# A change to a kernel

A Trainium2 kernel in raw Bass for eight cores. Each change is traced through the code before it is run; then its result is given, and at the end why.

## The inputs

From the reference program:

~~~python
D_MODEL = 2048
BATCH = 4
SEQ = 4096
DEPTH = 2
N_MIXERS = 2
N_MLA_LAYERS = (DEPTH + 1) // 2
N_CONV_LAYERS = DEPTH // 2
MLA_HEADS = 16
QK_NOPE_DIM = 128
QK_ROPE_DIM = 64
V_HEAD_DIM = 128
Q_LORA_RANK = 512
KV_LORA_RANK = 512
MLA_LATENT_DIM = Q_LORA_RANK + KV_LORA_RANK + QK_ROPE_DIM
ROPE_THETA = 10000.0
CONV_WIDTH = 3
D_FF = 4 * D_MODEL
Q_BLOCK = 128
NORM_EPS = 1e-6
N_MOD = 6
kernel_name = "hybrid_mla_shortconv_adaln_sandwich"
def setup_inputs(seed: int = 0) -> dict:
    key = jax.random.key(seed)
    ks = jax.random.split(key, 20)
    f32 = jnp.float32
    def nrm(k, shape, fan_in, mult=1.0):
        return jax.random.normal(k, shape, f32) * (mult * fan_in ** -0.5)
    x = jax.random.normal(ks[0], (BATCH, SEQ, D_MODEL), f32)
    c = jax.random.normal(ks[1], (BATCH, D_MODEL), f32)
    offsets = jax.random.randint(ks[2], (BATCH, 1), 0, 1024, dtype=jnp.int32)
    positions = jnp.arange(SEQ, dtype=jnp.int32)[None, :] + offsets
    w_mod = nrm(ks[3], (DEPTH, D_MODEL, N_MOD * D_MODEL), D_MODEL, 0.5)
    b_mod = 0.02 * jax.random.normal(ks[4], (DEPTH, N_MOD * D_MODEL), f32)
    norm_g = 1.0 + 0.05 * jax.random.normal(ks[5], (DEPTH, 4, D_MODEL), f32)
    mla_w_in = nrm(ks[6], (N_MLA_LAYERS, D_MODEL, MLA_LATENT_DIM), D_MODEL)
    mla_g_q = 1.0 + 0.05 * jax.random.normal(ks[7], (N_MLA_LAYERS, Q_LORA_RANK), f32)
    mla_g_kv = 1.0 + 0.05 * jax.random.normal(ks[8], (N_MLA_LAYERS, KV_LORA_RANK), f32)
    mla_w_uq = nrm(ks[9], (N_MLA_LAYERS, Q_LORA_RANK, MLA_HEADS, QK_NOPE_DIM + QK_ROPE_DIM), Q_LORA_RANK)
    mla_w_ukv = nrm(ks[10], (N_MLA_LAYERS, KV_LORA_RANK, MLA_HEADS, QK_NOPE_DIM + V_HEAD_DIM), KV_LORA_RANK)
    mla_w_o = nrm(ks[11], (N_MLA_LAYERS, MLA_HEADS * V_HEAD_DIM, D_MODEL), MLA_HEADS * V_HEAD_DIM)
    conv_w_in = nrm(ks[12], (N_CONV_LAYERS, D_MODEL, 3 * D_MODEL), D_MODEL)
    conv_w = nrm(ks[13], (N_CONV_LAYERS, CONV_WIDTH, D_MODEL), CONV_WIDTH)
    conv_w_out = nrm(ks[14], (N_CONV_LAYERS, D_MODEL, D_MODEL), D_MODEL)
    mlp_w_up = nrm(ks[15], (DEPTH, D_MODEL, D_FF), D_MODEL)
    mlp_w_down = nrm(ks[16], (DEPTH, D_FF, D_MODEL), D_FF)
    return {"x": x, "c": c, "positions": positions, "w_mod": w_mod, "b_mod": b_mod,
            "norm_g": norm_g, "mla_w_in": mla_w_in, "mla_g_q": mla_g_q, "mla_g_kv": mla_g_kv,
            "mla_w_uq": mla_w_uq, "mla_w_ukv": mla_w_ukv, "mla_w_o": mla_w_o,
            "conv_w_in": conv_w_in, "conv_w": conv_w, "conv_w_out": conv_w_out,
            "mlp_w_up": mlp_w_up, "mlp_w_down": mlp_w_down}
~~~

## The kernel

This version passes the check below. Parts that the changes do not touch are left out, as marked.

~~~python
import math
from contextlib import ExitStack
import numpy as np
import concourse.bass as bass
import concourse.mybir as mybir
from concourse.bass_utils import run_bass_kernel_spmd
F32 = mybir.dt.float32
BF16 = mybir.dt.bfloat16
I32 = mybir.dt.int32
AF = mybir.ActivationFunctionType
ALU = mybir.AluOpType
D = 2048
SEQ = 4096
NH = 16
EPS = 1e-6
SCALE = (128 + 64) ** -0.5
NEG = -30000.0
TW = 1028
ENGS = ("pe", "act", "dve", "pool", "sp")
DMA_POOL = 16
SEM_ROT = 30000
N_ROT = 3
class Buf:
    __slots__ = ("name", "w", "r", "dead")
    def __init__(self, name=""):
        self.name = name
        self.w = None
        self.r = []
        self.dead = False
class Op:
    __slots__ = ("eng", "fn", "deps", "dma", "sem", "val", "signal", "prev")
    def __init__(self, eng, fn, dma):
        self.eng = eng
        self.fn = fn
        self.deps = []
        self.dma = dma
        self.sem = None
        self.val = 0
        self.signal = dma
        self.prev = None
class Ctx:
    def __init__(self, nc, stack):
        self.nc = nc
        self.cnt_sems = {e: [stack.enter_context(nc.semaphore(f"c_{e}_{i}")) for i in range(N_ROT)]
                         for e in ("pe", "act", "dve", "pool")}
        self.cnt = {e: 0 for e in ENGS}
        self.dma_sems = {e: [stack.enter_context(nc.semaphore(f"d_{e}_{i}")) for i in range(DMA_POOL)]
                         for e in ("sp", "pool", "act")}
        self.dma_i = {e: 0 for e in ENGS}
        self.dma_last = {e: {} for e in ENGS}
class Prog:
    def __init__(self, ctx):
        self.ctx = ctx
        self.q = {e: [] for e in ENGS}
    def op(self, eng, name, reads, writes, *a, dma=False, **kw):
        o = Op(eng, (name, a, kw), dma)
        deps = []
# ... lines 58 to 83 left out
        return o
    def dma(self, eng, out, in_, reads=(), writes=(), **kw):
        return self.op(eng, "dma_start", reads, writes, dma=True, out=out, in_=in_, **kw)
    def mm(self, out, lhsT, rhs, start, stop, reads, writes, **kw):
        return self.op("pe", "matmul", reads, writes, out, lhsT=lhsT, rhs=rhs, start=start, stop=stop, **kw)
    def act(self, out, in_, func, reads, writes, **kw):
        return self.op("act", "activation", reads, writes, out=out, in_=in_, func=func, **kw)
    def acopy(self, out, in_, reads, writes):
        return self.op("act", "copy", reads, writes, out=out, in_=in_)
    def vcopy(self, out, in_, reads, writes):
        return self.op("dve", "tensor_copy", reads, writes, out=out, in_=in_)
    def tt(self, out, in0, in1, op, reads, writes, eng="dve"):
        return self.op(eng, "tensor_tensor", reads, writes, out=out, in0=in0, in1=in1, op=op)
    def ts(self, out, in0, s1, op0, reads, writes, s2=None, op1=None):
        kw = {} if op1 is None else {"op1": op1}
        return self.op("dve", "tensor_scalar", reads, writes, out=out, in0=in0, scalar1=s1, scalar2=s2, op0=op0, **kw)
    def stt(self, out, in0, s, in1, op0, op1, reads, writes):
        return self.op("dve", "scalar_tensor_tensor", reads, writes, out=out, in0=in0, scalar=s, in1=in1,
                       op0=op0, op1=op1)
# ... lines 103 to 123 left out
            def wait(sem, val):
                k = id(sem)
                if waited.get(k, 0) >= val:
                    return
                waited[k] = val
                eng.wait_ge(sem, val)
# ... lines 130 to 163 left out
class Tile:
    def __init__(self, handle, bufs):
        self.h = handle
        self.b = bufs
    def __getitem__(self, k):
        return self.h[k]
class Mem:
    def __init__(self, nc):
        self.nc = nc
        self.live = []
        self.n = 0
    def new(self, name, off, shape, dt, nb=1):
        size = (4 if dt in (F32, I32) else 2)
        for s in shape[1:]:
            size *= s
        assert off >= 16512 and off + size <= 229344 and off % 4 == 0, (name, off, size)
        assert size % nb == 0
        part = size // nb
        bufs = []
        gone = []
        for i in range(nb):
            lo, hi = off + i * part, off + (i + 1) * part
            b = Buf(f"{name}.{i}")
            seen = {}
            for ent in self.live:
                if ent[0] < hi and lo < ent[1]:
                    old = ent[2]
                    for o in ([old.w] if old.w is not None else []) + old.r:
                        seen[id(o)] = o
                    gone.append(ent)
            last = {}
            for o in seen.values():
                if o.dma:
                    b.r.append(o)
                else:
                    last.setdefault(o.eng, []).append(o)
            for os in last.values():
                b.r.extend(os)
            bufs.append(b)
        end = off + size
        for ent in gone:
            ent[2].dead = True
        left = []
        for lo, hi, b in self.live:
            if lo < end and off < hi:
                if lo < off:
                    left.append((lo, off, b))
                if hi > end:
                    left.append((end, hi, b))
            else:
                left.append((lo, hi, b))
        self.live = left
        for i, b in enumerate(bufs):
            self.live.append((off + i * part, off + (i + 1) * part, b))
        self.n += 1
        h = self.nc.alloc_sbuf_tensor_at(f"{name}_{self.n}", list(shape), dt, offset=off)
        return Tile(h, bufs)
    def split(self, tile, n):
        old, = tile.b
        lo, hi = [ent[:2] for ent in self.live if ent[2] is old][0]
        self.live = [ent for ent in self.live if ent[2] is not old]
        tile.b = [Buf(f"{old.name}/{k}") for k in range(n)]
        for b in tile.b:
            b.r = list(old.r)
            self.live.append((lo, hi, b))
def view(ap, dims):
    return bass.AP(ap.tensor, ap.offset, [list(ap.ap[0])] + [list(d) for d in dims])
def build(stop_after=99):
    nc = bass.Bass("TRN2", target_bir_lowering=False)
    def din(name, shape, dt=F32):
        return nc.dram_tensor(name, list(shape), dt, kind="ExternalInput")
# ... lines 235 to 256 left out
    out = nc.dram_tensor("out", [2, 16, 128, 2, 512], F32, kind="ExternalOutput")
    xrA = nc.dram_tensor("xrA", [2, 16, 128, TW], F32, kind="Internal")
    xrB = nc.dram_tensor("xrB", [2, 16, 128, TW], F32, kind="Internal")
    xrC = nc.dram_tensor("xrC", [2, 16, 128, 1024], F32, kind="Internal")
    yd = nc.dram_tensor("yd", [16, 128, TW], F32, kind="Internal")
    wob = nc.dram_tensor("wob", [16, 128, 16, 128], BF16, kind="Internal")
    oTd = nc.dram_tensor("oTd", [16, 128, 2, 512], BF16, kind="Internal")
    with ExitStack() as top:
        ctx = Ctx(nc, top)
        ps = top.enter_context(nc.psum_tensor("ps", [128, 8, 512], F32))
        PB = [Buf(f"ps{i}") for i in range(8)]
        P = Prog(ctx)
        M = Mem(nc)
        c0 = [16512]
        def const(name, shape, dt, nb=1):
            size = (4 if dt in (F32, I32) else 2)
            for s in shape[1:]:
                size *= s
            t = M.new(name, c0[0], shape, dt, nb)
            c0[0] += (size + 31) // 32 * 32
            assert c0[0] <= 22656
            return t
# ... lines 279 to 283 left out
        onesD = const("onesD", [128, 128], F32)
# ... lines 285 to 290 left out
        vec = const("vec", [128, 12, 16], F32, 12)
# ... lines 292 to 300 left out
        KB, HF, INVF, SHF = (cst[:, k:k + 1] for k in range(4))
# ... lines 302 to 311 left out
        def mod_load(i, v, kc, slot):
            P.dma("pool", slot[:], w_mod.ap()[i, kc * 128:(kc + 1) * 128, v * D:(v + 1) * D], writes=slot.b)
        def mod_mm(kc, slot, bank):
            for j in range(16):
                P.mm(ps[:, bank, 2 * j:2 * j + 2], slot[:, j * 128:(j + 1) * 128], chl[:, kc, :], kc == 0 and j == 0,
                     kc == 15, slot.b + chl.b, [PB[bank]], skip_group_check=True)
# ... lines 318 to 371 left out
        for kc in range(16):
# ... lines 373 to 376 left out
        for kc in range(16):
# ... lines 378 to 383 left out
        def prep_steps(b):
# ... lines 385 to 389 left out
            X = xh[b % 2]
            def load(kp):
                src = (xo if own else xp).ap()[s, :, 2 * kp:2 * kp + 2, :]
                t = xpc[kp % 4]
                P.dma("sp", t[:, :, 0:w], src, writes=t.b)
# ... lines 395 to 412 left out
            P.tt(accx[:, 0, 0:w], accx[:, 0, 0:w], accx[:, 1, 0:w], ALU.add, accx.b, accx.b)
        def drain(g):
            for _ in g:
                pass
        def step(g):
            next(g, None)
        p67 = [PB[6], PB[7]]
        def rms(dst, src_ps, rd, wr):
            P.act(dst, src_ps, AF.Ln, rd + eps.b, wr, bias=eps[:])
            P.act(dst, dst, AF.Exp, wr, wr, scale=-0.5)
        def xsum(b):
            w2 = 257 if b % 2 == 0 else 256
            for hf in range(2):
                P.mm(ps[:, 6 + hf, 0:w2], onesD[:], accx[:, 0, hf * w2:(hf + 1) * w2], True, True,
                     accx.b + onesD.b, [PB[6 + hf]])
            t = rst[b % 2]
            rms(t[:, 0:2 * w2].rearrange("p (a n) -> p a n", a=2), ps[:, 6:8, 0:w2], p67, t.b)
        bank = [0]
        def unit_kv(b, m):
            p = bank[0]
            bank[0] = (p + 1) % 6
            o = 2 if b % 2 == 0 else 0
            X = xh[b % 2]
            for kc in range(16):
                P.mm(ps[:, p, :], w_in[:, kc, m * 128:(m + 1) * 128], X[:, kc, o:o + 512], kc == 0, kc == 15,
                     [w_in.b[kc // 4], X.b[kc]], [PB[p]])
            return p, rst[b % 2][:, o:o + 512]
        def unit_q(b, m):
            p = bank[0] = (bank[0] + 1) // 2 * 2 % 6
            bank[0] = (p + 2) % 6
            X = xh[b % 2]
            for kc in range(16):
                for hf in range(2):
                    P.mm(ps[:, p + hf, 0:257], w_in[:, kc, m * 128:(m + 1) * 128], X[:, kc, 257 * hf:257 * hf + 257],
                         kc == 0, kc == 15, [w_in.b[kc // 4], X.b[kc]], [PB[p + hf]])
            return p
        def lat_sq(j, v, vb, m, n):
            q = accl if j == 0 else sql[j % 2]
            P.act(q[:, 0:n], v, AF.Square, [vb] + blat.b, q.b, bias=blat[:, m:m + 1])
            P.act(v, v, AF.Identity, [vb] + bglat.b + glat.b, [vb], scale=glat[:, m:m + 1], bias=bglat[:, m:m + 1])
            if j > 0:
                P.tt(accl[:, 0:n], accl[:, 0:n], q[:, 0:n], ALU.add, accl.b + q.b, accl.b)
        def bias_lat():
            P.vcopy(bhl[:, 0, :], vec[:, 0, :], [vec.b[0]], bhl.b)
            P.tt(tmp16[:], vec[:, 0, :], bhl[:, 0, :], ALU.subtract, [vec.b[0]] + bhl.b, tmp16.b)
            P.vcopy(bhl[:, 1, :], tmp16[:], tmp16.b, bhl.b)
            for m in range(9):
                for kc in range(16):
                    P.mm(ps[:, 6, 2 * m:2 * m + 2], w_in[:, kc, m * 128:(m + 1) * 128],
                         bhl[:, :, kc], kc == 0, kc == 15, [w_in.b[kc // 4]] + bhl.b, [PB[6]])
            P.vcopy(blat[:], ps[:, 6, 0:18:2], [PB[6]], blat.b)
            P.tt(blat[:], blat[:], ps[:, 6, 1:18:2], ALU.add, [PB[6]] + blat.b, blat.b)
            P.tt(bglat[:], blat[:], glat[:], ALU.mult, blat.b + glat.b, bglat.b)
        drain(prep_steps(0))
        for kc in range(16):
# ... lines 468 to 470 left out
        def kv_chain(b):
            s = b // 2
            blk = 2 * s + (b % 2)
            def sums():
                P.mm(ps[:, 6, :], onesL[:], accl[:, 0:512], True, True, accl.b + onesL.b, [PB[6]])
                r = r2[rcount[0] % 2]
                rcount[0] += 1
                rms(r[:, 0:512], ps[:, 6, :], [PB[6]], r.b)
                for j in range(4):
                    P.tt(c_kvT[:, j, blk * 512:(blk + 1) * 512], vkv[:, j, :], r[:, 0:512], ALU.mult,
                         [vkv.b[j]] + r.b, [c_kvT.b[blk]])
            def rope():
                P.mm(ps[:, 7, :], fold[:], vr[:], True, True, fold.b + vr.b, [PB[7]])
                P.acopy(krT[:, blk * 512:(blk + 1) * 512], ps[:, 7, :], [PB[7]], [krT.b[blk]])
            return sums, rope
        def q_chain(b):
            s = b // 2
            def sums():
                for hf in range(2):
                    P.mm(ps[:, 6 + hf, 0:257], onesL[:], accl[:, 257 * hf:257 * hf + 257], True, True,
                         accl.b + onesL.b, [PB[6 + hf]])
                r = r2[rcount[0] % 2]
                rcount[0] += 1
                rms(r[:, 0:514].rearrange("p (a n) -> p a n", a=2), ps[:, 6:8, 0:257], p67, r.b)
                for j in range(4):
                    P.tt(cqT[:, j, s, :], vq[:, j, :], r[:, 0:514], ALU.mult, [vq.b[j]] + r.b, [cqT.b[j]])
            return sums
        def late_bias():
            nonlocal c_kvT, cqT, krT, sql, r2
            for kc in range(16):
                mod_mm(kc, mring[kc], 7)
            mod_vec(0, 0, 7)
            bias_lat()
            sql = [M.new("sql", 215840 + 2080 * k, [128, 516], F32) for k in range(2)]
            r2 = [M.new("r2", 222080 + 2080 * k, [128, 516], F32) for k in range(2)]
            c_kvT = M.new("c_kvT", 22656, [128, 4, SEQ], BF16)
            M.split(c_kvT, 8)
            cqT = M.new("cqT", 55424, [128, 4, 4, 514], BF16, 4)
            krT = M.new("krT", 71936, [128, SEQ], BF16, 8)
        def mms(b, u):
            return unit_kv(b, u) if u < 5 else (unit_q(b, u), None)
        def evac(b, u, p, rs):
            rb = rst[b % 2].b
            if u < 4:
                P.tt(vkv[:, u, :], ps[:, p, :], rs, ALU.mult, [PB[p]] + rb, [vkv.b[u]])
            elif u == 4:
                P.tt(vr[:], ps[:, p, :], rs, ALU.mult, [PB[p]] + rb, vr.b)
            else:
                P.tt(vq[:, u - 5, :].rearrange("p (a n) -> p a n", a=2), ps[:, p:p + 2, 0:257],
                     rst[b % 2][:, 0:514].rearrange("p (a n) -> p a n", a=2), ALU.mult,
                     [PB[p], PB[p + 1]] + rb, [vq.b[u - 5]])
        def lat(b, u):
            s = b // 2
            if u < 4:
                lat_sq(u, vkv[:, u, :], vkv.b[u], u, 512)
            elif u == 4:
                cs, cb = (CSq[:, s, 2:514], CSq.b[s]) if b % 2 == 0 else (CSo[:, s, :], CSo.b[s])
                P.stt(vr[:], vr[:], blat[:, 4:5], cs, ALU.add, ALU.mult, vr.b + blat.b + [cb], vr.b)
            else:
                lat_sq(u - 5, vq[:, u - 5, :], vq.b[u - 5], u, 514)
# ... lines 531 to 592 left out
        def load_wat(h):
            if wat[h % 2] is None:
                wat[h % 2] = M.new("wat", 211712 + 4096 * (h % 2), [128, 4, 512], BF16)
            t = wat[h % 2]
            P.dma("pool", t[:], wat_d.ap()[h], writes=t.b)
        fb = [0]
        def proj_atoms(h):
            k = h % 2
            W = wat[k]
# ... lines 602 to 652 left out
        PT = [M.new("PT", 219904 + 1024 * k, [128, 512], BF16) for k in range(4)]
# ... lines 654 to 659 left out
        def mod_atoms():
            for n, (i, v, kc) in enumerate(mjobs):
                while mpos[0] < min(len(mjobs), n + 8):
                    m = mpos[0]
                    mod_load(*mjobs[m], mr[m % 8])
                    mpos[0] += 1
                mod_mm(kc, mr[n % 8], 3)
                if kc == 15:
                    mod_vec(i, v, 3)
                yield
        mg = mod_atoms()
        ocount = [0]
        def o_evac(h, s, hf):
            i = ocount[0] % 2
            L, R, O = lst[i], lrc[i], osb[i]
            bk, c = 4 + hf, slice(2 * hf, 2 * hf + 2)
            o = ps[:, bk, 0:258].rearrange("p (t c) -> p t c", t=2)
            P.ts(L[:, c], o[:, :, 128], 1e-30, ALU.max, [PB[bk]], L.b)
            P.op("dve", "reciprocal", L.b, R.b, out=R[:, c], in_=L[:, c])
            P.tt(O[:, c, :], o[:, :, 0:128], view(R[:, c], [[1, 2], [0, 128]]), ALU.mult, [PB[bk]] + R.b, [O.b[hf]])
        def o_out(h, s, i):
            O = osb[i]
            b = 6 + fb[0] % 2
            fb[0] += 1
            for t in range(4):
                P.mm(ps[:, b, 128 * t:128 * t + 128], O[:, t, :], identb[:], True, True, [O.b[t // 2]] + identb.b, [PB[b]])
            if s < 2:
                P.acopy(oTg0[:, h, 514 * s + 2:514 * s + 514], ps[:, b, :], [PB[b]], [oTg0.b[h]])
            else:
                P.acopy(oTs[i][:], ps[:, b, :], [PB[b]], oTs[i].b)
                P.dma("act", oTd.ap()[h, :, s - 2, :], oTs[i][:], reads=oTs[i].b, writes=[BoTd[h]])
        hchunks = [c for c in range(32) if c // 4 != 6]
        def halo_atoms(h):
# ... lines 693 to 706 left out
            for i, c in enumerate(hchunks):
                P.mm(ps[:, b, 0:8], V[:, c, 0:128], ph[:, 8 * i:8 * i + 8], i == 0, i == 27, [V.b[c // 4]] + ph.b,
                     [PB[b]], skip_group_check=True)
                P.mm(ps[:, b, 8:16], oneb[:], ph[:, 8 * i:8 * i + 8], False, i == 27, oneb.b + ph.b,
                     [PB[b]], skip_group_check=True)
            P.ts(rc[:], ps[:, b, 8:16], 1e-30, ALU.max, [PB[b]], rc.b)
            P.op("dve", "reciprocal", rc.b, rc.b, out=rc[:], in_=rc[:])
            P.tt(oTh[:, h, :], ps[:, b, 0:8], rc[:], ALU.mult, [PB[b]] + rc.b, [oTh.b[h]])
            if h == NH - 1:
                for s in range(2):
# ... lines 717 to 719 left out
        for h in range(NH):
            for s in range(4):
                lst_ = [(8 * j + c, "f") for j in range(s) for c in range(8)]
                lst_ += [(8 * s + 4 + c, "o") for c in range(4)]
                lst_ += [(8 * s + c, c) for c in range(4)]
                for n_, (c, kind) in enumerate(lst_):
                    chunks.append((h, s, c, kind, n_ == 0))
        NCH = len(chunks)
        perh = NCH // NH
        def emit_S(n):
# ... lines 730 to 733 left out
            pt = PT[n % 4]
            j = kind if kind not in ("f", "o") else 0
            w = 512 - 128 * j
            own = kind not in ("f", "o")
            P.mm(ps[:, sb, 0:w], K[:, c * 128:(c + 1) * 128], qn[:, s, 2 + 128 * j:514], True, False,
                 [K.b[c // 4], qn.b[s]], [PB[sb]], skip_group_check=own)
            P.mm(ps[:, sb, 0:w], krT[:, c * 128:(c + 1) * 128], q2[:, s, 2 + 128 * j:514], False, True,
                 [krT.b[c // 4], q2.b[s]], [PB[sb]], skip_group_check=own)
            if own:
                P.mm(ps[:, sb, 0:128], identb[:], trib[:], False, True, identb.b + trib.b, [PB[sb]],
                     skip_group_check=True)
            bias = KB if kind == "o" else 0.0
            P.act(pt[:, 0:w], ps[:, sb, 0:w], AF.Exp, [PB[sb]] + (cst.b if kind == "o" else []), pt.b,
                  scale=SCALE, bias=bias)
        def emit_PV(n):
            h, s, c, kind, first = chunks[n]
            V = Vt[h % 2]
            pt = PT[n % 4]
            j = kind if kind not in ("f", "o") else 0
            for t in range(j, 4):
                bk, oc = 4 + t // 2, 129 * (t % 2)
                P.mm(ps[:, bk, oc:oc + 129], pt[:, 128 * (t - j):128 * (t - j) + 128], V[:, c, :],
                     first and t in (0, 2), t == kind, pt.b + [V.b[c // 4]], [PB[bk]], skip_group_check=True)
        emit_S(0)
        emit_S(1)
# ... lines 759 to 761 left out
        NATOM = 27
        for n in range(NCH):
            h, s, c, kind, first = chunks[n]
            nn = n % perh
            if nn == 40:
                P.dma("pool", wob.ap()[h], wo_d.ap()[h], writes=[Bwob[h]])
            if nn == 0:
                pgen = proj_atoms(h + 1) if h + 1 < NH else iter(())
# ... lines 770 to 773 left out
            if nn == perh - 2:
                drain(pgen)
            if n + 2 < NCH:
                emit_S(n + 2)
# ... lines 778 to 786 left out
            md += 160.5 / NCH
            if md >= 1.0 and not first:
                step(mg)
                md -= 1.0
            since = 0 if first else since + 1
            if pend is not None and since == 2:
                o_out(*pend)
                pend = None
# ... lines 795 to 801 left out
        o_out(*pend)
        drain(mg)
        units = [wob.ap()[dm] for dm in range(16)] * 2
        def mlp_units(l):
            u = []
            for q in range(4):
                u += [wup_d.ap()[l, q * 16 + f] for f in range(16)]
                u += [wdn_d.ap()[l, q, dm] for dm in range(16)]
            return u * 2
        conv_units = [wci_d.ap()[m, s_] for m in range(16) for s_ in (1, 2, 0)] + [wco_d.ap()[dm] for dm in range(16)]
        units += mlp_units(0) + conv_units * 2 + mlp_units(1)
        ring = [None] * 8
        NU = len(units)
        ui = [0, 0]
        def wload():
            i = ui[0]
            if i >= NU:
                return
            ui[0] += 1
            k = (i + 5) % 8
            if ring[k] is None:
                ring[k] = M.new("wr", 154240 + 4096 * k, [128, 16, 128], BF16)
            P.dma("pool", ring[k][:], units[i], reads=[Bwob[i % 16]] if i < 32 else [], writes=ring[k].b)
        def next_w():
            i = ui[1]
            ui[1] += 1
            while ui[0] < min(NU, i + 8):
                wload()
            return ring[(i + 5) % 8]
        T = [M.new("T", 187008 + 4128 * k, [128, TW], F32) for k in range(10)]
        rl, sq, sqd, a1, a2, xr_, hx = T[0:2], T[2], T[3], T[4:6], T[6], T[7:9], T[9]
        Y = [None]
        def newY(w):
            Y[0] = M.new("Y", 22656, [128, 16, w], F32, 16)
        A_OFF, B_OFF = 88448, 121344
        nset = [0]
        def mm_unit(W, rhs, rbufs, w):
            nb, nw = (4, 257) if w == TW else (2, 512)
            nsets = 8 // nb
            s0 = nb * (nset[0] % nsets)
            nset[0] += 1
            for kc in range(16):
                for j in range(nb):
                    P.mm(ps[:, s0 + j, 0:nw], W[:, kc, :], rhs(kc, j, nw), kc == 0, kc == 15, W.b + [rbufs[kc]],
                         [PB[s0 + j]])
            return ps[:, s0:s0 + nb, 0:nw], [PB[s0 + j] for j in range(nb)]
        def flat(ap, w):
            n = 4 if w == TW else 2
            return ap.rearrange("p (a n) -> p a n", a=n)
        def ysum(acc, w):
            nb, nw = (4, 257) if w == TW else (2, 512)
            s0 = nb * (nset[0] % (8 // nb))
            nset[0] += 1
            for j in range(nb):
                P.mm(ps[:, s0 + j, 0:nw], onesD[:], acc[:, j * nw:(j + 1) * nw], True, True, acc.b + onesD.b,
                     [PB[s0 + j]])
            rms(flat(acc[:, 0:w], w), ps[:, s0:s0 + nb, 0:nw], [PB[s0 + j] for j in range(nb)], acc.b)
        def sq_add(acc, dm, src, sbufs, scratch, w, eng="dve"):
            if dm == 0:
                P.act(acc[:, 0:w], src, AF.Square, sbufs, acc.b)
                return lambda: None
            P.act(scratch[:, 0:w], src, AF.Square, sbufs, scratch.b)
            return lambda: P.tt(acc[:, 0:w], acc[:, 0:w], scratch[:, 0:w], ALU.add, acc.b + scratch.b, acc.b, eng=eng)
        def post(g, gate, rstd, w, xsrc, xbufs, xdst, dbufs, from_yd=None, wx=None, need2=True):
            def load(dm):
                t = xr_[dm % 2]
                if wx is None:
                    P.dma("sp", t[:, 0:w], xsrc(dm), reads=xbufs(dm), writes=t.b)
                else:
                    P.dma("sp", t[:, 0:w].rearrange("p (a n) -> p a n", a=2), xsrc(dm), reads=xbufs(dm), writes=t.b)
            def yload(dm):
                t = hx
                P.dma("sp", t[:, 0:w], yd.ap()[dm, :, 0:w], reads=[from_yd[dm]], writes=t.b)
            load(0)
            if from_yd is not None:
                yload(0)
            prev = None
            for dm in range(16):
                if dm + 1 < 16:
                    load(dm + 1)
                x = xr_[dm % 2]
                if from_yd is None:
                    y, yb = Y[0][:, dm, 0:w], [Y[0].b[dm]]
                else:
                    y, yb = hx[:, 0:w], hx.b
                if prev is not None:
                    add = sq_add(a2, dm - 1, prev[0], prev[1], sq, w)
                P.stt(y, y, vec[:, gate, dm:dm + 1], rstd[:, 0:w], ALU.mult, ALU.mult, yb + [vec.b[gate]] + rstd.b, yb)
                if from_yd is None:
                    P.tt(y, y, x[:, 0:w], ALU.add, yb + x.b, yb)
                    src, sb_ = y, yb
                else:
                    P.tt(x[:, 0:w], y, x[:, 0:w], ALU.add, yb + x.b, x.b)
                    src, sb_ = x[:, 0:w], x.b
                    if dm + 1 < 16:
                        yload(dm + 1)
                if need2:
                    P.dma("sp", xdst(dm), src, reads=sb_, writes=dbufs(dm))
                else:
                    P.dma("sp", xdst(dm), src.rearrange("p (a n) -> p a n", a=2), reads=sb_)
                if need2:
                    if prev is not None:
                        add()
                    prev = (src, sb_)
                    if from_yd is not None:
                        add = sq_add(a2, dm, src, sb_, sq, w)
                        add()
                        prev = None
                yield
            if need2:
                if prev is not None:
                    sq_add(a2, 15, prev[0], prev[1], sq, w)()
                yield
                ysum(a2, w)
        def hpass(dst, av, bv, w, src=None, sbufs=None, tmp=None):
            def load(kc):
                t = xr_[kc % 2]
                P.dma("sp", t[:, 0:w], src(kc), reads=sbufs(kc), writes=t.b)
            if src is not None:
                load(0)
            for kc in range(16):
                if src is not None:
                    if kc + 1 < 16:
                        load(kc + 1)
# ... lines 926 to 928 left out
                t = tmp[kc % len(tmp)]
                P.stt(t[:, 0:w], x, vec[:, av, kc:kc + 1], a2[:, 0:w], ALU.mult, ALU.mult, xb + [vec.b[av]] + a2.b, t.b)
                P.act(dst[:, kc, 0:w], t[:, 0:w], AF.Identity, t.b + [vec.b[bv]], [dst.b[kc]], bias=vec[:, bv, kc:kc + 1])
                yield
        def mk_rhs(t, w):
            return lambda kc, j, nw: t[:, kc, j * nw:(j + 1) * nw]
        def dbl(name):
            return [[Buf(f"{name}{g}_{dm}") for dm in range(16)] for g in range(2)]
        BxA, BxB, BxC = dbl("xA"), dbl("xB"), dbl("xC")
        Byd = [Buf(f"yd{dm}") for dm in range(16)]
        def x_in(g):
            return lambda dm: xo.ap()[2 * g:2 * g + 2, :, dm, :].rearrange("s p t -> p s t")
        def piece(d, g):
            return lambda dm: d.ap()[g, dm]
        def bufs(bb, g):
            return lambda dm: [bb[g][dm]]
        newY(TW)
        bg = iter(())
# ... lines 947 to 949 left out
        for g in range(2):
            if g == 1:
                oT = oTg1
                hT = M.new("hT", B_OFF, [128, 16, TW], BF16, 16)
                def o_bg():
                    yield from post(0, 2, a1[0], TW, x_in(0), lambda dm: [], piece(xrA, 0), bufs(BxA, 0), wx=2)
                    yield from hpass(hT, 4, 3, TW, tmp=[hx, sq])
                bg = o_bg()
            for dm in range(16):
                W = next_w()
                if g == 0 and dm == 0:
                    oTg1 = M.new("oTg1", A_OFF, [128, 16, TW], BF16, 16)
                    for h in range(16):
                        P.dma("sp", oTg1[:, h, :].rearrange("p (s n) -> p s n", s=2)[:, :, 2:514], oTd.ap()[h],
                              reads=[BoTd[h]], writes=[oTg1.b[h]])
                    for s in range(2):
                        P.vcopy(oTg1[:, :, 514 * s:514 * s + 2], oTh[:, :, 4 + 2 * s:6 + 2 * s], oTh.b, oTg1.b)
                o, ob = mm_unit(W, mk_rhs(oT, TW), oT.b, TW)
                if g == 0:
                    P.acopy(flat(Y[0][:, dm, :], TW), o, ob, [Y[0].b[dm]])
                    sq_add(a1[0], dm, Y[0][:, dm, :], [Y[0].b[dm]], sqd, TW)()
                else:
                    t = rl[dm % 2]
                    P.acopy(flat(t[:], TW), o, ob, t.b)
                    P.dma("sp", yd.ap()[dm], t[:], reads=t.b, writes=[Byd[dm]])
                    sq_add(a1[1], dm, t[:], t.b, sqd, TW, "pool")()
                step(bg)
            ysum(a1[g], TW)
        drain(bg)
        def mlp(l, w, hT, bgs, nxt_h, slow):
            for g in range(2):
                bg = bgs[g]
                tick = [0]
                def bstep(pace=2 if slow and g == 0 else 1):
                    tick[0] += 1
                    if tick[0] % pace == 0:
                        step(bg)
                hbg = iter(())
                for q in range(4):
                    aT = M.new("aT", A_OFF, [128, 16, w], BF16, 16)
                    for f in range(16):
                        W = next_w()
                        o, ob = mm_unit(W, mk_rhs(hT, w), hT.b, w)
                        t = rl[f % 2]
                        P.act(flat(t[:, 0:w], w), o, AF.Relu, ob, t.b)
                        P.act(aT[:, f, :], t[:, 0:w], AF.Square, t.b, [aT.b[f]])
                        bstep()
                    if q == 0:
                        if not (slow and g == 0):
                            drain(bg)
                        newY(w)
                    if q == 1:
                        drain(bg)
                    for dm in range(16):
                        W = next_w()
                        if q == 3 and dm == 0 and nxt_h[g] is not None:
                            hT2 = M.new("hT", B_OFF, [128, 16, TW if nxt_h[g][1] == TW else 1024], BF16, 16)
                            hbg = nxt_h[g][0](hT2)
                        o, ob = mm_unit(W, mk_rhs(aT, w), aT.b, w)
                        y, yb = Y[0][:, dm, :], [Y[0].b[dm]]
                        if q < 2:
                            bstep()
                        if q == 0:
                            P.acopy(flat(y, w), o, ob, yb)
                        else:
                            P.tt(flat(y, w), o, flat(y, w), ALU.add, ob + yb, yb)
                        if q == 3:
                            sq_add(a1[g], dm, y, yb, sqd, w)()
                            step(hbg)
                drain(hbg)
                ysum(a1[g], w)
                if nxt_h[g] is not None:
                    hT = hT2
            return hT
        def hgen(av, bv, w, d, bb, g, wx=False):
            def f(hT2):
                return hpass(hT2, av, bv, w, src=piece(d, g), sbufs=bufs(bb, g), tmp=[rl[1], hx])
            return (f, w)
        hT = mlp(0, TW, hT,
                 [post(1, 2, a1[1], TW, x_in(1), lambda dm: [], piece(xrA, 1), bufs(BxA, 1), from_yd=Byd, wx=2),
                  post(0, 5, a1[0], TW, piece(xrA, 0), bufs(BxA, 0), piece(xrB, 0), bufs(BxB, 0))],
                 [hgen(4, 3, TW, xrA, BxA, 1), hgen(7, 6, TW, xrB, BxB, 0)], True)
        post_in = [post(1, 5, a1[1], TW, piece(xrA, 1), bufs(BxA, 1), piece(xrB, 1), bufs(BxB, 1)), None]
        def own_cols(d, g):
            return lambda dm: d.ap()[g, dm].rearrange("p (s t) -> p s t", s=2)[:, :, 2:514]
        post_in[1] = post(0, 8, a1[0], 1024, own_cols(xrB, 0), bufs(BxB, 0), piece(xrC, 0), bufs(BxC, 0), wx=2)
        for g in range(2):
            bg = post_in[g]
            gT = M.new("gT", A_OFF, [128, 16, 1024], BF16, 16)
            for m in range(16):
                c, z, acc = rl[0], rl[1], sqd
                o, ob = mm_unit(next_w(), mk_rhs(hT, TW), hT.b, TW)
                P.acopy(flat(c[:], TW), o, ob, c.b)
                step(bg)
                o, ob = mm_unit(next_w(), mk_rhs(hT, TW), hT.b, TW)
                P.tt(flat(z[:], TW), o, flat(c[:], TW), ALU.mult, ob + c.b, z.b)
                if g == 0:
                    P.ts(z[:, 0:2], z[:, 0:2], HF, ALU.mult, z.b + cst.b, z.b)
                zv = z[:].rearrange("p (s t) -> p s t", s=2)
                av = acc[:, 0:1024].rearrange("p (s t) -> p s t", s=2)
                P.ts(av, zv[:, :, 2:514], cw[:, m, 2:3], ALU.mult, z.b + cw.b, acc.b)
                P.stt(av, zv[:, :, 1:513], cw[:, m, 1:2], av, ALU.mult, ALU.add, z.b + cw.b + acc.b, acc.b)
                P.stt(av, zv[:, :, 0:512], cw[:, m, 0:1], av, ALU.mult, ALU.add, z.b + cw.b + acc.b, acc.b)
                W = next_w()
                s0 = 4 * (nset[0] % 2)
                nset[0] += 1
                for kc in range(16):
                    for j in range(2):
                        P.mm(ps[:, s0 + j, :], W[:, kc, :], hT[:, kc, 514 * j + 2:514 * j + 514], kc == 0, kc == 15,
                             W.b + [hT.b[kc]], [PB[s0 + j]])
                P.tt(gT[:, m, :].rearrange("p (s t) -> p s t", s=2), ps[:, s0:s0 + 2, :], av, ALU.mult,
                     [PB[s0], PB[s0 + 1]] + acc.b, [gT.b[m]])
            drain(bg)
            newY(1024)
            if g == 0:
                hT2 = M.new("hT", B_OFF, [128, 16, TW], BF16, 16)
                hbg = hpass(hT2, 7, 6, TW, src=piece(xrB, 1), sbufs=bufs(BxB, 1), tmp=[rl[1], hx])
            else:
                hT2 = M.new("hT", B_OFF, [128, 16, 1024], BF16, 16)
                hbg = hpass(hT2, 10, 9, 1024, src=piece(xrC, 0), sbufs=bufs(BxC, 0), tmp=[rl[1], hx])
            nset[0] = 0
            for dm in range(16):
                W = next_w()
                o, ob = mm_unit(W, mk_rhs(gT, 1024), gT.b, 1024)
                y, yb = Y[0][:, dm, :], [Y[0].b[dm]]
                P.acopy(flat(y, 1024), o, ob, yb)
                sq_add(a1[g], dm, y, yb, sqd, 1024)()
                step(hbg)
            drain(hbg)
            ysum(a1[g], 1024)
            nset[0] = 0
            hT = hT2
        def out_piece(g):
            return lambda dm: out.ap()[g, dm]
        mlp(1, 1024, hT,
            [post(1, 8, a1[1], 1024, own_cols(xrB, 1), bufs(BxB, 1), piece(xrC, 1), bufs(BxC, 1), wx=2),
             post(0, 11, a1[0], 1024, piece(xrC, 0), bufs(BxC, 0), out_piece(0), None, need2=False)],
            [hgen(10, 9, 1024, xrC, BxC, 1), None], False)
        drain(post(1, 11, a1[1], 1024, piece(xrC, 1), bufs(BxC, 1), out_piece(1), None, need2=False))
        P.emit()
    return nc
def make_in_maps(x, c, positions, w_mod, b_mod, norm_g, mla_w_in, mla_g_q, mla_g_kv, mla_w_uq, mla_w_ukv,
                 mla_w_o, conv_w_in, conv_w, conv_w_out, mlp_w_up, mlp_w_down):
    f32 = np.float32
    con = np.ascontiguousarray
    x = np.asarray(x, f32)
    c = np.asarray(c, f32)
    positions = np.asarray(positions, np.int32)
    invf = (10000.0 ** (-np.arange(0, 64, 2, dtype=np.float64) / 64) / (2 * np.pi)).astype(f32)
    shf = np.concatenate([np.full(64, 0.25), np.full(32, 0.5), np.zeros(32)]).astype(f32)
    kk = np.arange(128)[:, None]
    qq = np.arange(128)[None, :]
    w_in = np.asarray(mla_w_in, f32)[0]
    rope = w_in[:, 1024:1088]
    w_in = np.concatenate([w_in[:, 512:1024], rope, rope[:, 32:], rope[:, :32], w_in[:, :512]], axis=1)
    wq = np.asarray(mla_w_uq, f32)[0].transpose(1, 0, 2)
    wkv = np.asarray(mla_w_ukv, f32)[0].transpose(1, 0, 2)
    wat = np.concatenate([wkv, wq, wq[:, :, 160:192], wq[:, :, 128:160]], axis=2)
    gq = np.asarray(mla_g_q, f32)[0].reshape(4, 128).T
    gkv = np.asarray(mla_g_kv, f32)[0].reshape(4, 128).T
    def sq(w):
        return con(np.asarray(w, f32)[0].reshape(16, 128, 16, 128).transpose(2, 1, 0, 3))
# ... lines 1112 to 1128 left out
    for core in range(8):
# ... lines 1130 to 1146 left out
        cst[:, 2] = np.tile(invf, 4)
        cst[:, 3] = shf
        hm = np.zeros((128, 28, 8), f32)
        for i, ch in enumerate(k for k in range(32) if k // 4 != 6):
            j, oth = ch // 8, ch % 8 >= 4
            for s in range(4):
                if s < j or (s == j and (not oth or not half)):
                    hm[:, i, 2 * s:2 * s + 2] = NEG
                if ch % 8 == 7 and s == (j if half else j + 1):
                    hm[127, i, 2 * s] = NEG
        hm = hm.reshape(128, 224)
        maps.append(dict(shared, xo=xo, xp=xp, poso=poso, posp=posp, cst=cst, hm=hm,
                         cvec=con(c[b].reshape(16, 128).T)))
    return maps
def kernel(**inputs):
    maps = make_in_maps(**inputs)
    nc = build()
    res = run_bass_kernel_spmd(nc, maps, core_ids=list(range(8)))
    out = np.empty((4, SEQ, D), np.float32)
    for core in range(8):
        b, half = core // 2, core % 2
        r = np.asarray(res.results[core]["out"], np.float32).reshape(2, D, 2, 512)
        for s in range(4):
            a = (2 * s + half) * 512
            out[b, a:a + 512] = r[s // 2, :, s % 2, :].T
    return out
~~~

## The check

Each version is built for the chip and then run in the instruction-level simulator with its race detector on. The run must end, and the outputs must be finite and agree with the reference within bounds. A version can fail by a data race, a semaphore race, a deadlock, NaN or inf, wrong values, a read of memory that it has not written, or a refusal by the build. The simulator fills memory that was never written with NaN and refuses most reads of bytes that still belong to an earlier tile. The race detector takes semaphore waits and drains, with what follows from them, as order. Queue order serves between TensorE's matmuls and transposes, except in the row-tile case below; on another engine it does not order a compute instruction's write after an earlier compute instruction's read, whatever the distance. It also counts as data races, when nothing orders them, two engines on one PSUM bank and 32-partition quadrant, reads included; two matmuls from different row tiles of one tiling mode into one bank and quadrant; and two Pool instructions in which different Q7 cores both read or both write the same 16 partitions, the cores being counted from each operand's start partition. A wait on an engine's compute instruction covers its earlier compute instructions. Most reads of SBUF or PSUM bytes last written under another tensor's name are refused, padding included.

## Change 1, to the kernel above

~~~diff
--- before.py
+++ after.py
@@ -848,9 +848,14 @@
         def flat(ap, w):
             n = 4 if w == TW else 2
             return ap.rearrange("p (a n) -> p a n", a=n)
-        def ysum(acc, w):
+        held = []
+        def let_go():
+            for f in held:
+                f()
+            held.clear()
+        def ysum(acc, w, wide=False):
             nb, nw = (4, 257) if w == TW else (2, 512)
-            s0 = nb * (nset[0] % (8 // nb))
+            s0 = nb * (nset[0] % (8 // nb)) if not wide else 4 * (nset[0] % 2)
             nset[0] += 1
             for j in range(nb):
                 P.mm(ps[:, s0 + j, 0:nw], onesD[:], acc[:, j * nw:(j + 1) * nw], True, True, acc.b + onesD.b,
@@ -973,9 +978,85 @@
                     P.acopy(flat(t[:], TW), o, ob, t.b)
                     P.dma("sp", yd.ap()[dm], t[:], reads=t.b, writes=[Byd[dm]])
                     sq_add(a1[1], dm, t[:], t.b, sqd, TW, "pool")()
+                let_go()
                 step(bg)
-            ysum(a1[g], TW)
+            held.append(lambda g=g: ysum(a1[g], TW))
         drain(bg)
+        def last_quarter(aT):
+            while ui[0] < NU - 8:
+                wload()
+            W = [ring[(NU - 16 + k + 5) % 8] for k in range(8)]
+            for k in range(8):
+                t = M.new("wx", B_OFF + 4096 * k, [128, 16, 128], BF16)
+                P.dma("pool", t[:], units[NU - 8 + k], writes=t.b)
+                W.append(t)
+            XT = [M.new("xt", o, [128, 16, 256], F32, 4) for o in (187008, 187008 + 6 * 4128)]
+            S = [M.new("ls", 187008 + 4 * 4128 + 2048 * k, [128, 512], F32) for k in range(2)]
+            A0 = M.new("la", 187008 + 5 * 4128, [128, 512], F32)
+            A23 = [M.new("la", 187008 + 5 * 4128 + 2048 + 1024 * k, [128, 256], F32) for k in range(2)]
+            Yt = M.new("Y", 22656, [128, 16, 1024], F32, 16)
+            YB = []
+            for dm in range(16):
+                row = [Buf(f"Yt{dm}_{k}") for k in range(4)]
+                for b in row:
+                    b.r = list(Yt.b[dm].r)
+                YB.append(row)
+            def xload(lot):
+                t = XT[lot % 2]
+                for i in range(4):
+                    P.dma("sp", t[:, 4 * i:4 * i + 4, :],
+                          xrC.ap()[1, 4 * i:4 * i + 4, :, 256 * lot:256 * lot + 256].rearrange("d p t -> p d t"),
+                          reads=BxC[1][4 * i:4 * i + 4], writes=[t.b[i]])
+            def sums(A, n):
+                bk = nset[0] % 8
+                nset[0] += 1
+                P.mm(ps[:, bk, 0:n], onesD[:], A[:, 0:n], True, True, A.b + onesD.b, [PB[bk]])
+                rms(A[:, 0:n], ps[:, bk, 0:n], [PB[bk]], A.b)
+            def fin(lot, dm, A, a0, eng):
+                t0 = 256 * lot
+                y, yb = Yt[:, dm, t0:t0 + 256], [YB[dm][lot]]
+                P.stt(y, y, vec[:, 11, dm:dm + 1], A[:, a0:a0 + 256], ALU.mult, ALU.mult, yb + [vec.b[11]] + A.b, yb)
+                xt = XT[lot % 2]
+                P.tt(y, y, xt[:, dm, :], ALU.add, yb + [xt.b[dm // 4]], yb, eng=eng)
+                if dm % 2 == 1:
+                    P.dma("sp", out.ap()[1, dm - 1:dm + 1, :, lot // 2, t0 % 512:t0 % 512 + 256].rearrange("d p t -> p d t"),
+                          Yt[:, dm - 1:dm + 1, t0:t0 + 256], reads=[YB[dm - 1][lot], YB[dm][lot]])
+            xload(0)
+            xload(1)
+            for p, (t0, n, A) in enumerate([(0, 512, A0), (512, 256, A23[0]), (768, 256, A23[1])]):
+                lots = range(t0 // 256, (t0 + n) // 256)
+                for dm in range(16):
+                    bk = nset[0] % 8
+                    nset[0] += 1
+                    for kc in range(16):
+                        P.mm(ps[:, bk, 0:n], W[dm][:, kc, :], aT[:, kc, t0:t0 + n], kc == 0, kc == 15,
+                             W[dm].b + [aT.b[kc]], [PB[bk]])
+                    y, yb = Yt[:, dm, t0:t0 + n], [YB[dm][k] for k in lots]
+                    P.tt(y, ps[:, bk, 0:n], y, ALU.add, [PB[bk]] + yb, yb)
+                    if dm == 0:
+                        P.act(A[:, 0:n], y, AF.Square, yb, A.b)
+                    else:
+                        q = S[dm % 2]
+                        P.act(q[:, 0:n], y, AF.Square, yb, q.b)
+                        P.tt(A[:, 0:n], A[:, 0:n], q[:, 0:n], ALU.add, A.b + q.b, A.b,
+                             eng="pool" if p == 1 and dm < 12 else "dve")
+                    if dm == 1 and p > 0:
+                        if p == 1:
+                            sums(A0, 512)
+                        else:
+                            sums(A23[0], 256)
+                            xload(2)
+                            xload(3)
+                    if p > 0 and dm >= 2:
+                        for e in range(16 * (dm - 2) // 14, 16 * (dm - 1) // 14):
+                            if p == 1:
+                                fin(0, e, A0, 0, "dve")
+                                fin(1, e, A0, 256, "pool")
+                            else:
+                                fin(2, e, A23[0], 0, "pool" if e % 2 else "dve")
+            sums(A23[1], 256)
+            for e in range(16):
+                fin(3, e, A23[1], 0, "pool" if e % 2 else "dve")
         def mlp(l, w, hT, bgs, nxt_h, slow):
             for g in range(2):
                 bg = bgs[g]
@@ -993,6 +1074,7 @@
                         t = rl[f % 2]
                         P.act(flat(t[:, 0:w], w), o, AF.Relu, ob, t.b)
                         P.act(aT[:, f, :], t[:, 0:w], AF.Square, t.b, [aT.b[f]])
+                        let_go()
                         bstep()
                     if q == 0:
                         if not (slow and g == 0):
@@ -1000,6 +1082,9 @@
                         newY(w)
                     if q == 1:
                         drain(bg)
+                    if q == 3 and nxt_h[g] is None:
+                        last_quarter(aT)
+                        return None
                     for dm in range(16):
                         W = next_w()
                         if q == 3 and dm == 0 and nxt_h[g] is not None:
@@ -1017,7 +1102,7 @@
                             sq_add(a1[g], dm, y, yb, sqd, w)()
                             step(hbg)
                 drain(hbg)
-                ysum(a1[g], w)
+                held.append(lambda g=g: ysum(a1[g], w))
                 if nxt_h[g] is not None:
                     hT = hT2
             return hT
@@ -1040,6 +1125,7 @@
                 c, z, acc = rl[0], rl[1], sqd
                 o, ob = mm_unit(next_w(), mk_rhs(hT, TW), hT.b, TW)
                 P.acopy(flat(c[:], TW), o, ob, c.b)
+                let_go()
                 step(bg)
                 o, ob = mm_unit(next_w(), mk_rhs(hT, TW), hT.b, TW)
                 P.tt(flat(z[:], TW), o, flat(c[:], TW), ALU.mult, ob + c.b, z.b)
@@ -1076,7 +1162,7 @@
                 sq_add(a1[g], dm, y, yb, sqd, 1024)()
                 step(hbg)
             drain(hbg)
-            ysum(a1[g], 1024)
+            held.append(lambda g=g: ysum(a1[g], 1024, g == 0))
             nset[0] = 0
             hT = hT2
         def out_piece(g):
@@ -1085,7 +1171,6 @@
             [post(1, 8, a1[1], 1024, own_cols(xrB, 1), bufs(BxB, 1), piece(xrC, 1), bufs(BxC, 1), wx=2),
              post(0, 11, a1[0], 1024, piece(xrC, 0), bufs(BxC, 0), out_piece(0), None, need2=False)],
             [hgen(10, 9, 1024, xrC, BxC, 1), None], False)
-        drain(post(1, 11, a1[1], 1024, piece(xrC, 1), bufs(BxC, 1), out_piece(1), None, need2=False))
         P.emit()
     return nc
 def make_in_maps(x, c, positions, w_mod, b_mod, norm_g, mla_w_in, mla_g_q, mla_g_kv, mla_w_uq, mla_w_ukv,
~~~

### Trace

1. Hunks in order.
- `held`, `let_go`, `ysum(..., wide)`: defers `ysum`; `wide` picks `s0 = 4 * (nset[0] % 2)`.
- Wo loop: `let_go()` before `step(bg)`; `ysum(a1[g], TW)` deferred.
- `last_quarter`: ring loads; new tiles `wx` at `B_OFF`, `xt`, `ls`, `la` over `T`, `Yt` at 22656; PSUM banks `nset % 8`; Pool adds; DMAs from `xrC`, to `out`.
- `mlp`: `let_go()` in the up loop; early exit at `q == 3` when `nxt_h[g] is None`; `ysum` deferred.
- Conv loop: `let_go()`; deferred `ysum(a1[g], 1024, g == 0)`.
- Final `drain(post(1, 11, ...))` removed.

2. Is each deferred `ysum` issued before its rstd is read?
- `a1[0]` after Wo g=0: released at g=1, dm=0, before `step(bg)`, whose `post(0, 2, a1[0], ...)` is the first reader.
- `a1[1]` after Wo g=1: still held during `drain(bg)`, which does not use it. Released at f=0 of `mlp(0)`, before `bstep()` starts `post(1, 2, a1[1])`.
- In `mlp` and conv, `let_go()` precedes `bstep()` / `step(bg)` at the first unit of the next group.
- The lambdas bind `g=g`; `w` is a parameter of that `mlp` call and stays fixed.
- `mlp(1)` g=1 returns before appending, and its `post` is gone, so nothing stays held.
Every reader finds the finished rstd.

3. Does the deferred `ysum` overwrite a bank that is not yet evacuated? At each `let_go()` the unit's PSUM reader (`acopy` or Relu) has been recorded already. Conv g=1, m=0: `nset` = 0, unit 0 takes banks 0-3 and is read by `P.acopy(flat(c[:], TW), o, ob, c.b)`. The wide `ysum` has `nset` = 1, so `s0` = 4, banks 4-5. The next unit has `nset` = 2, banks 0-3. After conv g=1, `mlp(1)` unit 0 takes banks 0-1 and `ysum` banks 2-3. All accesses name `PB[...]`. `run` and `emit` and the body of `op` are left out; the declared buffers match the banks used.

4. Weight ring. NU = 32 + 256 + 128 + 256 = 672. At g=1, q=3 the last `next_w` has i = NU-17 = 655 and loads up to `ui[0]` = 663. `while ui[0] < NU - 8` loads unit 663 into slot (663+5)%8 = 4, the slot of unit 655, whose matmuls are recorded as readers. Units 656..663 sit in slots (661+k)%8, equal to `(NU - 16 + k + 5) % 8`. Units 664..671 go to `wx`. `W[dm]` is therefore `wdn[1, 3, dm]` for all sixteen dm.

5. Space.
- `wx`: 121344 + 8·4096 = 154112, below the ring at 154240. It overlays `hT`, whose last readers are the q=3 up matmuls, inherited by `M.new`.
- `XT[0]`: 187008..203392, 16384 bytes.
- `S`: 203520..207616.
- `A0`: 207648..209696.
- `A23`: 209696..211744.
- `XT[1]`: 211776..228160, under the 229344 bound by 1184 bytes.
No overlaps. The `T` tiles beneath have no later user, because `bg` was drained at q=0 and the function returns.

6. Order of the `xt` loads. `XT[0]` holds lot 0, then lot 2; `XT[1]` lot 1, then lot 3. In p=1, e runs over `range(16*(dm-2)//14, 16*(dm-1)//14)`: dm=2 gives 0..0, dm=8 gives 6..7, dm=15 gives 14..15. All 16 are covered, so lots 0 and 1 finish in p=1. `xload(2)` and `xload(3)` come at p=2, dm=1, with `writes=[t.b[i]]` behind those readers. `fin(2, ...)` starts at dm=2. `BxC[1]` was written by `post(1, 8, ...)`, drained in g=0 at q=0, and is named in `reads`. This one holds.

7. The sums. `sums(A0, 512)` runs at p=1, dm=1, after all sixteen p=0 adds. `sums(A23[0], 256)` runs at p=2, dm=1. Each takes a fresh bank from `nset`, is a single matmul with start set, and is at most 512 columns wide. The Pool adds have SBUF operands only. The one PSUM-reading add, `P.tt(y, ps[:, bk, 0:n], y, ...)`, is on DVE with one PSUM input. The operands are legal.

8. Who writes `Yt` before its first read? In `mlp(1)` g=1, `newY(w)` at q=0 creates a tensor through `alloc_sbuf_tensor_at(f"{name}_{self.n}", ..., offset=off)`, named `Y_n` at 22656. It is written by `P.acopy(flat(y, w), o, ob, yb)` at q=0 and by the adds at q=1 and q=2. It holds the partial down projection of three quarters.
`last_quarter` then runs `Yt = M.new("Y", 22656, [128, 16, 1024], F32, 16)`. `self.n += 1` has advanced, so this is a second tensor, `Y_m`, over the same bytes 22656..88192.
The first use of `Yt` is at p=0, dm=0:
`y, yb = Yt[:, dm, t0:t0 + n], ...`
`P.tt(y, ps[:, bk, 0:n], y, ALU.add, [PB[bk]] + yb, yb)`
Here `y` is `in1`, a read of `Yt[:, 0, 0:512]`. No DMA, copy or memset into `Yt` precedes it. The last write to these bytes was the q=2 add under the name `Y_n`.

9. Is that read at least ordered? `M.new` collects the old writer and readers of each overlapped buffer into `b.r`, and `b.r = list(Yt.b[dm].r)` copies them to `YB[dm][k]`. The add lists `yb` as a write, so it follows the q=2 DVE add; the bytes hold the right partial sums and no race arises. Ordering does not change the name: the check refuses most reads of bytes last written under another tensor's name. The instruction reads before it writes, so the refusal comes on every schedule, at the first down unit of the last quarter.

10. Do other new names share the fault? `wx` and `xt` are filled by DMA first. `S` is written by `P.act(q[:, 0:n], ...)` before the add. `A0` and `A23` are written by the dm=0 Square over the `0:n` they later read. Only `Yt` starts with a read.

11. Remaining places. The output DMA reads `Yt[:, dm-1:dm+1, t0:t0+256]` and names both `YB` entries. Lot 3 goes to `out[1, :, :, 1, 256:512]`, and the four lots cover `out[1]` once each. The DRAM side carries the `d p t -> p d t` rearrangement while the SBUF side keeps partitions in dim 0. Consecutive Pool adds into `A23[0]` use all 128 partitions from partition 0, so each Q7 core stays on its own 16. The removed `post` takes with it its `xr_` loads and `out` stores, which `xload` and `fin` replace. The end-of-kernel wait for output DMAs lies in `emit`, left out.

12. Weighing. The build has no visible ground for refusal: offsets fit, operands are legal, and the old `Y` buffers marked dead are not used again. The deferred sums, ring arithmetic and bank use close in steps 2 to 7. The certain fault is in steps 8 and 9: the DVE add at p=0, dm=0 reads `Yt`, a freshly named tensor whose bytes were last written as the earlier `Y`. The forecast is a refused read of another tile's data.

Verdict before the run: it reads memory that it has not written, or goes out of bounds (chance of passing: 6 in 100).

### Result

The version read memory that it had not written, or went out of bounds.

~~~text
RuntimeError: Attempt to read data for sbuf tensor Y_166_210 (id: 173) accessed memory that's potentially conflicting with
  - Y_147_191 (line 219, 
~~~

## Trying a fix

Steps 8 and 9 found this. `Y_166` is `Yt` and `Y_147` is the tile of `newY(w)`, nineteen `M.new` calls earlier; the message is cut after line 219. A repair can keep the `Y[0]` tile and hand its last writer to `YB`.

~~~diff
--- before.py
+++ after.py
@@ -995,9 +995,10 @@
             A0 = M.new("la", 187008 + 5 * 4128, [128, 512], F32)
             A23 = [M.new("la", 187008 + 5 * 4128 + 2048 + 1024 * k, [128, 256], F32) for k in range(2)]
-            Yt = M.new("Y", 22656, [128, 16, 1024], F32, 16)
+            Yt = Y[0]
             YB = []
             for dm in range(16):
                 row = [Buf(f"Yt{dm}_{k}") for k in range(4)]
                 for b in row:
+                    b.w = Yt.b[dm].w
                     b.r = list(Yt.b[dm].r)
                 YB.append(row)
~~~

`Y[0]` has the same shape and address, so the first add reads bytes under the name that wrote them. Copying `w` makes the q=2 add a true predecessor of every lot's first read. No space is added and no tile overlays `Y`. The risk left is a race or wrong value in the later sums, `fin` or output DMAs, which the stopped run never reached; their printed buffers and arithmetic close. Chance of passing: 88 in 100.

The patched version passed the check.

The pass confirms the naming fault and shows the later sums, `fin` and output DMAs clean in the check; the patched version was not run on a chip. The addresses and the arithmetic stay as they were, so the patch brings the names in line for the check and gives up nothing of the change. The `b.w` line was not tested alone, and its effect rests on the left-out body of `op`.

## Why change 1 failed

The deciding rule is the check's: most reads of bytes last written under another tensor's name are refused, and the first add into `Yt` is such a read. In the passing kernel each `newY` tile is first filled by an `acopy`, before any add reads it.

By the code only the checker objects: `M.new` reserves the offset without touching data and hands the old writer on as a dependency, so a chip would likely read the right sums (not run).

The trace in hindsight. Steps 8 and 9 decided it. Recounts agree: NU = 672, unit 663 in slot 4, `wx` ending at 154112, `XT[1]` ending at 228160, `Yt` at 22656..88192. Step 9's ordering claim and step 3's bank order rest on the left-out body of `op`; step 11 left the final output wait to `emit`. The trace named no second fault. The pass of the patched version, which differs only in the `Yt` and `b.w` lines, settles the deferred sums, ring slots, banks and Pool adds for the check, not for the chip.

To carry over. When a change re-slices a live accumulator by allocating a new tile at the same offset, check whether its first access is a read; partial sums have to be read under the name that wrote them. When the old tile is kept and only its dependency buffers are split, copy the last writer as well as the readers.
